# A change to a kernel

A Trainium2 kernel in raw Bass. Each change is traced through the code before it is run; then its result is given, and at the end why.

## The inputs

From the reference program:

~~~python
D_MODEL = 1024
BATCH = 1
SEQ = 256
DEPTH = 2
HEAD_DIM = 64
BLOCK = 128
LRU_WIDTH = D_MODEL // 2
LRU_BLOCKS = 8
LRU_BLOCK = LRU_WIDTH // LRU_BLOCKS
CONV_WIDTH = 4
LRU_C = 8.0
FOX_HEADS = (D_MODEL // 2) // HEAD_DIM
DIL_HEADS = (D_MODEL // 2) // HEAD_DIM
DIL_PATTERN = ((128, 1), (512, 4), (2048, 16))
SWA_Q_HEADS = (D_MODEL // 2) // HEAD_DIM
SWA_KV_HEADS = 2
SWA_WINDOW = 128
MEM_LEN = 256
XA_HEADS = 4
XA_HEAD_DIM = D_MODEL // XA_HEADS
D_FF = 4 * D_MODEL
ROPE_THETA = 10000.0
EPS = 1e-6
N_EVEN = (DEPTH + 1) // 2
N_ODD = DEPTH // 2
FOX_W = FOX_HEADS * HEAD_DIM
DIL_W = DIL_HEADS * HEAD_DIM
SWA_QW = SWA_Q_HEADS * HEAD_DIM
SWA_KW = SWA_KV_HEADS * HEAD_DIM
AB_IN = 2 * LRU_WIDTH + 3 * FOX_W + FOX_HEADS
AB_MIX = LRU_WIDTH + FOX_W
CD_IN = 3 * DIL_W + SWA_QW + 2 * SWA_KW
CD_MIX = DIL_W + SWA_QW
DEPTH_2 = 1
GRID_W = 64
N_Q_HEADS = 8
N_KV_HEADS = 2
ATTN_WIDTH = N_Q_HEADS * HEAD_DIM
KV_WIDTH = N_KV_HEADS * HEAD_DIM
Q_BLOCK = 128
DN_HEADS = 8
def setup_inputs(seed=0):
    out = dict(first_inputs(seed))
    for name, value in second_inputs(seed + 1).items():
        if name != "x":
            out[name + "_2"] = value
    return out
def setup_inputs(seed=0):
    import zlib
    import numpy as np
    out = dict(_drawn_inputs(seed))
    spreads = {}
    factors = {'lru_b_a': 8.0,
     'lru_b_i': 3.425,
     'cd_sink': 8.0,
     'xa_norm': 3.073,
     'b_ada_2': 5.005,
     'norm1_w_2': 3.358,
     'q_norm_w_2': 8.0,
     'k_norm_w_2': 8.0,
     'dn_norm_w_2': 7.719,
     'norm2_w_2': 3.332}
    for name, (base, spread) in spreads.items():
        noise = np.random.default_rng([zlib.crc32(name.encode()), seed]).standard_normal(out[name].shape)
        drawn = base * np.exp(spread * noise) if base else spread * noise
        out[name] = __import__('jax').numpy.asarray(drawn.astype(out[name].dtype))
    for name, factor in factors.items():
        out[name] = (out[name] * factor).astype(out[name].dtype)
    return out
~~~

## The kernel

This version passes the check below. Parts that the changes do not touch are left out, as marked.

~~~python
import itertools
import math
from contextlib import ExitStack
import numpy as np
import concourse.bass as bass
from concourse import mybir
F32 = mybir.dt.float32
ALU = mybir.AluOpType
ACT = mybir.ActivationFunctionType
AX = mybir.AxisListType
P = 128
S = 256
D = 1024
DC = D // P
# ... lines 15 to 27 left out
COLS = {}
NCOL = 0
for _name, _n in (("ab_norm", 8), ("cd_norm", 8), ("xa_norm0", 8), ("xa_norm1", 8),
                  ("mem_norm0", 8), ("mem_norm1", 8), ("mlp_norm0", 8), ("mlp_norm1", 8),
                  ("final_norm", 8), ("norm1", 8), ("norm2", 8), ("conv_w", 16), ("conv_b", 4),
# ... lines 33 to 37 left out
CONS = {}
NCON = 0
for _name, _n in (("ones", P), ("eps", 1), ("ident", P), ("rot2", P),
# ... lines 41 to 45 left out
def constants():
    c = np.zeros((P, NCON), np.float32)
    def put(name, a):
        at, n = CONS[name]
        a = np.asarray(a, np.float32).reshape(a.shape[0], -1)
        c[:a.shape[0], at:at + n] = a
    i = np.arange(P)
    put("ident", np.eye(P))
    put("ones", np.ones((P, P)))
# ... lines 55 to 93 left out
def dense_units(a):
# ... lines 95 to 106 left out
    for layer in range(2):
# ... lines 108 to 118 left out
        for i, (c, r) in enumerate(itertools.product(range(0, D, 512), range(0, FF, D))):
# ... lines 120 to 136 left out
def program(nc, a, out, plan):
    ctx = ExitStack()
    with ctx:
        def sb(name, n):
            return ctx.enter_context(nc.sbuf_tensor(name, [P, n], F32))
        def sem(name):
            return ctx.enter_context(nc.semaphore(name))
        ring = sb("ring", SLOTS * UNIT)
# ... lines 145 to 151 stand in the diff
            if len(shape) == 2:
                return v.rearrange("p (a b) -> p a b", a=shape[0])
            if len(shape) == 3:
                return v.rearrange("p (a b c) -> p a b c", a=shape[0], b=shape[1])
            return v
        def col(name, i=0, n=1):
            at = COLS[name][0] + i
            return cols[:, at:at + n]
        def con(name, *shape):
            return view(cons, CONS[name][0], *(shape or (CONS[name][1],)))
        ident, ones, eps = con("ident"), con("ones"), con("eps")
# ... lines 163 to 166 left out
        xT, hT, memT = view(xTt, 0, DC, S), view(hTt, 0, DC, S), view(side, 0, DC, S)
        qT, kT, vt, yT = (view(arena, 2048 * i, *((2, 1024) if i == 2 else (DC, S))) for i in range(4))
        pr2, pr, pT = view(arena, 8192, 4, 2, S), view(arena, 9216, 2, 2, S), view(arena, 10240, 2, 512)
        sq, epsm = view(arena, 8192, DC, S), view(more, 1152, P)
        up, uc = view(side, 0, 4, 259), view(side, 1040, 4, S)
        gt = view(arena, 6144, 4, S)
        lru_w = view(lru_w_, 0, 8, P)
        l_r, l_i, l_a = view(side, 0, 4, S), view(arena, 8192, 4, S), view(arena, 9216, 4, S)
# ... lines 175 to 179 left out
        hid, hrelu = view(arena, 0, FC, S), view(more, 0, 2, 512)
# ... lines 181 to 183 left out
        uz = [more[:, S * i:S * (i + 1)] for i in range(4)]
# ... lines 185 to 187 left out
        vh = [view(arena, 11264 + 512 * i, 4, P) for i in range(3)] + [view(more, 0, 4, P)]
        quarters = [more[:, S * i:S * (i + 1)] for i in range(4)]
        cv, cp = view(arena, 0, 12, S), view(arena, 8192, 12, 260)
        dz = view(arena, 6144, 4, S)
        tA, tB = view(arena, 7168, 4, S), view(arena, 8192, 4, S)
        cth, dzt = view(arena, 5120, 4, S), view(more, 0, 4, S)
        gq, gk, gv = view(side, 0, 4, S), view(arena, 3072, 2, S), view(arena, 3584, 2, P)
        ra2, rb2 = view(arena, 4096, 2, S), view(arena, 4608, 2, S)
        gaT, d_o = view(side, 1024, 4, S), view(side, 0, 4, S)
# ... lines 197 to 204 left out
        d_vf, d_vs, d_v2 = view(more, 0, 2, 8, HD), view(arena, 7168, 2, 8, HD), view(arena, 8192, 2, 8, HD)
# ... lines 206 to 208 left out
        rw = [more[0:NE, S * i:S * (i + 1)] for i in range(4)]
        Ph, Pq = view(arena, 10240, 2, 512), view(side, 1024, 2, 2 * P)
        tg, hg = view(side, 0, 2, S), view(side, 512, 2, S)
        hgT, yq, PGq = view(side, 1536, 2, 2, P), view(arena, 11264, 2, S), view(arena, 11776, 2, S)
        sat = [0]
        def small(*shape):
            v = view(sml, sat[0], *shape)
            sat[0] += math.prod(shape)
            return v
        hba, hbi, c4 = small(4), small(4), small(4)
        sp_t = [small(4) for _ in range(4)]
        nmx, den, es, mxr = small(2, 2), small(2, 2), small(2, 2), small(2, 2)
        csil, modc, g1s, g2s, wq8, hgt1 = small(8), small(48), small(8), small(8), small(1), small(8)
        beta, gl, gct, ekd = small(2, NE), small(2, NE), small(2, NE), small(2, NE)
        sp_a = [small(2, NE) for _ in range(4)]
        alog = small(NE)
# ... lines 225 to 230 stand in the diff
        GATES_AT = plan[2]
        NDENSE = len(units)
        NU = 6
        LSLOT, ASLOT, TSLOT, GSLOT, R0, R1 = ((GATES_AT - SLOTS + i) % SLOTS for i in range(SLOTS))
# ... lines 235 to 241 left out
        def halves_at(i):
            if i == SLOTS + 2:
                return (arena, 8192), (cons, LATE)
            t, at = slot_at(i)
            return (t, at), (t, at + UNIT // 2)
        def slot_ap(u):
            w, nr, ncol = units[u]
            if u >= NDENSE:
                return [t[:, at:at + UNIT // 2] for t, at in halves_at(slot_of[u])]
            t, at = slot_at(slot_of[u])
            return t[:, at:at + (nr // P) * ncol].rearrange("p (c n) -> p c n", n=ncol)
# ... lines 253 to 265 left out
        hs_ready = sem("h_scaled")
        vw_ready, vh_ready, vp_ready, v_ready = sem("value_weights_summed"), sem("memory_summed"), sem("value_copied"), sem("values")
        ws_ready, q_copied, q_ready = sem("weights_and_rows_summed"), sem("first_product_copied"), sem("quarters")
        norm_sq, h_ready = sem("norm_squares"), sem("h_ready")
        sum_ready, raw_ready, raw_act = sem("squares_summed"), sem("raw_rows"), sem("raw_rows_scalar")
# ... lines 271 to 282 left out
        cin_ready, cv_ready, cvt_ready, cvs_ready = sem("conv_in"), sem("convolved"), sem("conv_tanh"), sem("conv_silu")
        l2_sq, l2_ready = sem("head_squares"), sem("head_normed")
        ba_th, g_ready, gc_ready, gx_ready = sem("beta_tanh"), sem("log_decay"), sem("cumulated"), sem("decay_rate")
        dd_ready, dec_ready, er_ready = sem("decay_diff"), sem("decay_exp"), sem("decay_row_exp")
        kg_ready, kd_ready, ekd_ready, ekx_ready = sem("decayed_kq"), sem("decayed_k_rows"), sem("tile_decay"), sem("tile_exp")
# ... lines 288 to 293 stand in the diff
        fin_dve, fin_act = sem("result_chunks_vector"), sem("result_chunks_scalar")
        last_part = [sem(f"last_unit_part{i}_loaded") for i in range(4)]
        dve_step, act_step = sem("dve_step"), sem("act_step")
        blocks_out, blocks_in, inv_out = sem("blocks_stored"), sem("blocks_loaded"), sem("inverses_stored")
# ... lines 298 to 316 left out
        FINISHED = (0, 1, 2, 3, 6, 7, 4, 5)
# ... lines 318 to 322 left out
        def sum_count(layer, i, which):
            return 4 * (7 * layer + i - 1) + SUMS_OF_UP.get(i, ("s1", "s2", "s3", "s4")).index(which) + 1
        def hid_count(layer, i):
            return 30 * layer + 2 + 4 * i
        def wide_sum(k):
            return wsum[2][:, k, :] if k < 3 else rs[:, :]
        NORMS = ("ab", "mem", "xa0", "mlp0", "cd", "xa1", "mlp1", "final", "n1", "n2")
        SUMMED = ("mem", "xa0", "mlp0", "cd", "xa1", "mlp1", "final")
        FOLDED = ("mlp0", "cd", "mlp1")
        def raw(k):
            return (lru_w_, rtp)[k // 4][:, S * (k % 4):S * (k % 4) + S]
# ... lines 334 to 339 left out
        def copied(eng, *names):
            for name in names:
                b, _, use = fillings[name]
                eng.wait_ge(freed[b], use)
# ... lines 344 to 353 left out
        def _(pe):
            at, bank, hs = [0], [0], [0]
            def fill(name, b=None):
                if b is None:
                    b = bank[0]
                    bank[0] = (b + 1) % 4
                if taken[b]:
                    pe.wait_ge(freed[b], taken[b])
                taken[b] += 1
                fillings[name] = (b, None, taken[b])
                return pb[:, b, :]
            def mark(ins, name, complete=True, u=None):
                b, _, use = fillings[name]
                marks[b] += 1
                ins.then_inc(filled[b], 1)
                if complete:
                    fillings[name] = (b, marks[b], use)
                if u is not None:
                    unit_read[u] = (b, marks[b])
            def take():
                while at[0] in ada_units:
                    at[0] += 1
                u = at[0]
                at[0] += 1
                if u < len(units) - 1:
                    pe.wait_ge(loaded[slot_of[u]], (32 if slot_of[u] == SLOTS + 2 else 16) * nth[u])
                return slot_ap(u), u
            def mm(o, l, r, st, sp):
                return nc.tensor.matmul(o, l, r, start=st, stop=sp)
# ... lines 383 to 386 left out
            def columns(tag, rhs, kc=DC, ready=None, middle=None, banks=(None, None), order=None):
                w, u = take()
                nt = w.shape[2] // P
                for b in range(0, nt, 2):
                    ps = fill(f"{tag}{b // 2}", banks[b // 2])
                    for j in range(2):
                        for i, k in enumerate(order or range(kc)):
                            if ready is not None and b == 0 and j == 0:
                                ready(i)
                            last = mm(ps[:, j * S:(j + 1) * S], w[:, k, (b + j) * P:(b + j + 1) * P],
                                      rhs(k) if callable(rhs) else rhs[:, k, :], i == 0, i == kc - 1)
                    mark(last, f"{tag}{b // 2}", u=u if b + 2 >= nt else None)
                    if b == 0 and middle is not None:
                        middle()
            def raw_columns(tag, norm_tag):
                n = FOLDED.index(norm_tag)
                def ready(i):
                    if norm_tag == "cd":
                        pe.wait_ge(raw_act, 4 + i + 1)
                    elif i % 2 == 0:
# ... lines 407 to 409 left out
                columns(tag, raw, ready=ready, middle=lambda: norm_of_sum(norm_tag),
                        order=FINISHED if norm_tag == "cd" else None, banks=(4, 5))
            def norm_of_sum(tag, squares_=sq, b=None):
                ps = fill(f"norm_{tag}", b)
                pe.wait_ge(sum_ready, SUMMED.index(tag) + 1)
                mark(mm(ps[:, 0:S], ones, squares_[:, 0, :], True, True), f"norm_{tag}")
# ... lines 416 to 422 left out
            def twice(tag, w):
                for g in range(2):
                    ps = fill(f"{tag}{g}")
                    for k in range(DC):
                        last = mm(ps[:, 0:S], w[:, k, g * P:(g + 1) * P], hT[:, k, :], k == 0, k == DC - 1)
                    mark(last, f"{tag}{g}")
            def norm(tag, sq=sq):
                ps = fill(f"norm_{tag}")
                for c in range(DC):
                    pe.wait_ge(norm_sq, 8 * NORMS.index(tag) + c + 1)
# ... lines 433 to 696 left out
            def cross(layer):
                columns(f"xk{layer}_0_", raw, ready=lambda k: pe.wait_ge(mn_ready, 9 * layer + k + 1), banks=(5, 6))
                norm_of_sum(f"xa{layer}")
                columns(f"xk{layer}_1_", raw)
                for i in range(2):
# ... lines 702 to 711 left out
                    for n, (j, l, r, sums, weights) in enumerate((((0, 0), "11", "11", 0, 0), ((3, 1), "12", "21", 0, 0),
# ... lines 713 to 715 left out
                        if sums:
                            pe.wait_ge(vh_ready, 4 * layer + sums)
# ... lines 718 to 727 left out
                columns(f"xq{layer}_0_", hT, ready=ready)
# ... lines 729 to 733 left out
                columns(f"xq{layer}_1_", hT, middle=first_scores)
# ... lines 735 to 742 left out
                project(7, final=True)
            def up_columns(layer, i, ready):
                w, u = take()
# ... lines 746 to 752 left out
                rhs = {"1": hT[:, HALF[0], TOK[0]], "5": ut[0], "6": ut[1], "7": ut[2], "4": ut[3],
                       "2": hT[:, HALF[1], TOK[0]], "3": hT[:, HALF[1], TOK[1]]}
                for x in "1567423":
# ... lines 756 to 761 left out
                    if i == 1 and x in "5674":
                        pe.wait_ge(ut_ready, 4 * layer + "5674".index(x) + 1)
# ... lines 764 to 777 left out
            def mlp(layer):
                up_unit[layer, 0] = at[0]
# ... lines 780 to 784 left out
                for i in range(8):
                    side_, g = divmod(i, 4)
                    w, u = take()
# ... lines 788 to 823 left out
            def turned(*rs):
                for r in rs:
# ... lines 826 to 830 left out
            columns("cd_kc", hT, ready=ready)
            turned(0, 1)
            w, u = take()
            rows("cd_vc", hT, w, u, 0, 512)
            turned(2, 3)
            columns("cd_qd", hT)
            w, u = take()
            twice("cd_kd", w)
            turned(4, 5)
            rows("cd_vd", hT, w, u, 2 * P, P)
# ... lines 841 to 844 left out
                pe.wait_ge(rot_ready, 7)
            paired(CD, {"dil": dil_ready, "swa": swa_ready}, between_cd, lambda: open_projection("cdo"),
                   {"dil": ("cd_vc0", "cd_vc1"), "swa": ("cd_vd0", "cd_vd1")})
            copied(pe, *outs("swa"))
# ... lines 849 to 863 stand in the diff
                for k in range(DC):
                    if t == 0:
# ... lines 866 to 872 stand in the diff
            ps = fill("gc")
            for t in range(TT):
                for d in range(2):
                    mm(ps[:, 16 * t + 8 * d:16 * t + 8 * d + 8], cum[:, d, :], gl[:, t, 8 * d:8 * d + 8], True, True)
                last = mm(ps[:, 32 + 16 * t:48 + 16 * t], ones, gl[:, t, :], True, True)
            mark(last, "gc")
            def head_sums(tag, chunks, b=None):
                ps = fill(f"{tag}_sum", b)
                for i, (c, sq_, count) in enumerate(chunks):
# ... lines 882 to 896 left out
            w, u = take()
            twice("ak", w)
            head_spread("l2", (2, 3, 0, 1), rs[0:16, :], 1)
            rows("av", hT, w, u, 2 * P, P)
# ... lines 901 to 916 left out
            for i, tag in enumerate(("dv", "dz")):
                w, u = take()
                for c in range(4):
# ... lines 920 to 923 left out
                    for k in range(DC):
                        last = mm(ps[:, j * S:(j + 1) * S], w[:, k, c * P:(c + 1) * P], hT[:, k, :], k == 0, k == DC - 1)
# ... lines 926 to 947 left out
            def one(b, rows_, at, n, l, r):
                return mm(pb[rows_, b, at:at + n], l, r, True, True)
# ... lines 950 to 1071 left out
            columns("wo0_", sga, ready=lambda k: pe.wait_ge(mg_ready, k // 2 + 1))
# ... lines 1073 to 1088 left out
            pe.wait_ge(sum_ready, len(SUMMED) + 1)
            token_sums(0)
            route(range(6, 8))
            pe.wait_ge(norm_sq, 8 * NORMS.index("n2") + 8)
# ... lines 1093 to 1134 left out
        def full(eng, name):
            b, m, _ = fillings[name]
            eng.wait_ge(filled[b], m)
            return pb[:, b, :], freed[b]
        def pairs(ps):
# ... lines 1140 to 1143 left out
        def _(sp):
# ... lines 1145 to 1168 left out
            sp.dma_start(xT, a["xT"].rearrange("(c p) t -> p c t", p=P)).then_inc(x_in, 16)
            sp.wait_ge(x_in, 16)
            for u in range(len(units)):
# ... lines 1172 to 1199 left out
                t, at = slot_at(slot_of[u])
                n = nr // P * ncol
                if u < len(units) - 1:
                    sp.dma_start(t[:, at:at + n], w[:, 0:n]).then_inc(loaded[slot_of[u]], 16)
                else:
                    for i in range(4):
                        part = slice(i * UNIT // 4, (i + 1) * UNIT // 4)
                        sp.dma_start(t[:, at:at + UNIT][:, part], w[:, part]).then_inc(last_part[i], 16)
# ... lines 1208 to 1214 left out
            for i in range(2):
                sp.wait_ge(fin_dve, i + 1)
                sp.wait_ge(fin_act, i + 1)
                sp.dma_start(out.rearrange("(c p) t -> p c t", p=P)[:, 4 * i:4 * i + 4, :], xT[:, 4 * i:4 * i + 4, :]).then_inc(out_sent, 16)
            sp.wait_ge(out_sent, 32)
        @block.gpsimd
        def _(pool):
# ... lines 1222 to 1225 left out
            for c in range(DC):
                nc.gpsimd.tensor_scalar(raw(c), memT[:, c, :], col("mem_norm1", c), None, ALU.mult).then_inc(mn_ready, 1)
# ... lines 1228 to 1261 left out
        def _(act):
            def fn(o, i, f, **kw):
                return nc.scalar.activation(o, i, f, **kw)
            steps = [0]
            def link(ins):
                steps[0] += 1
                ins.then_inc(act_step, 1)
                act.wait_ge(act_step, steps[0])
            def copy(name, dst, src=lambda ps: ps, scale=1.0):
                ps, free = full(act, name)
                fn(dst, src(ps), ACT.Copy, scale=scale).then_inc(free, 1)
            def squares(src, names=None, signal=None, base=0, dst=sq):
                for c in range(DC):
# ... lines 1275 to 1278 left out
                    fn(dst[:, c, :], src[:, c, :], ACT.Square).then_inc(norm_sq, 1)
            def pair_squares(tag, gain=None):
                for i in range(4):
                    copied(act, f"{tag}{i // 2}_{i % 2}")
                    if gain is not None:
                        fn(raw(2 * i + 1), xT[:, 2 * i + 1, :], ACT.Copy, scale=gain(2 * i + 1)).then_inc(raw_act, 1)
                    fn(sq[:, 2 * i:2 * i + 2, :], xT[:, 2 * i:2 * i + 2, :], ACT.Square).then_inc(norm_sq, 2)
            def root(tag):
                ps, free = full(act, f"norm_{tag}")
                fn(rt[:, :], ps[:, 0:S], ACT.Sqrt, scale=1.0 / D, bias=eps).then_inc(free, 1)
# ... lines 1289 to 1291 left out
            def shift(at):
                for c in range(DC):
                    shifted[0] += 1
                    act.wait_ge(hs_ready, shifted[0])
                    fn(hT[:, c, :], hT[:, c, :], ACT.Identity, bias=modc[:, at + c:at + c + 1]).then_inc(h_ready, 1)
# ... lines 1297 to 1299 left out
            def gates(n):
                ps, free = full(act, f"sg{n // 2}_{n % 2}")
                dst = (sga, sgd)[n // 4]
                fn(dst[:, 2 * (n % 4):2 * (n % 4) + 2, :], pairs(ps), ACT.Tanh, scale=0.5).then_inc(free, 1)
# ... lines 1304 to 1363 left out
            fn(csil, col("c", 0, 8), ACT.Tanh, scale=0.5).then_inc(c_tanh, 1)
            act.wait_ge(pads, 1)
            for i in range(2):
                copy(f"ab_u{i}", up[:, 2 * i:2 * i + 2, 3:3 + S], pairs)
            act.wait_ge(sp_abs, 2)
            fn(fz[1], fz[0], ACT.Exp, scale=-1.0).then_inc(sp_exp, 1)
            for i in range(2):
                copy(f"ab_gate{i}", gt[:, 2 * i:2 * i + 2, :], pairs)
            act.wait_ge(hb_ready, 1)
            for c in range(4):
                ps, free = full(act, f"lr{c}")
                fn(l_r[:, c, :], ps[:, 0:S], ACT.Tanh, scale=0.5, bias=hba[:, c:c + 1])
                fn(l_i[:, c, :], ps[:, S:2 * S], ACT.Tanh, scale=0.5, bias=hbi[:, c:c + 1]).then_inc(free, 1)
            copy("ab_q0", qT[:, 0:2, :], pairs, 0.125)
# ... lines 1378 to 1382 left out
            copy("ab_q1", qT[:, 2:4, :], pairs, 0.125)
# ... lines 1384 to 1386 left out
            for i in range(2):
                copy(f"ab_k{i}", kT[:, 2 * i:2 * i + 2, :], pairs)
            for t in range(TT):
                copy(f"ab_v{t}", vt[:, t, 0:512])
            def mem_squares(i):
                if i in (1, 2):
                    act.wait_ge(mem_in, 16)
                    c = 4 * i - 4
                    fn(hT[:, c:c + 4, :], memT[:, c:c + 4, :], ACT.Square).then_inc(norm_sq, 4)
            paired(FOX, lambda c: yT[:, 4 + c, :], mem_squares)
            def cross(layer, added):
                if layer == 0:
                    root("mem")
                pair_squares(added)
                for j in range(2):
                    copy(f"xk{layer}_0_{j}", kT[:, 2 * j:2 * j + 2, :], pairs)
                root(f"xa{layer}")
                for j in range(2):
                    copy(f"xk{layer}_1_{j}", kT[:, 4 + 2 * j:6 + 2 * j, :], pairs)
# ... lines 1406 to 1409 left out
                def copy_q(i):
                    copy(f"xq{layer}_{i // 2}_{i % 2}", qT[:, 2 * i:2 * i + 2, :], pairs, 1.0 / 16)
# ... lines 1412 to 1414 left out
            def up_squares(layer, i):
# ... lines 1416 to 1428 left out
                def square(z, f, t):
                    fn(hid[:, 4 * i + 2 * f:4 * i + 2 * f + 2, TOK[t]], pairs(z), ACT.Square).then_inc(hid_ready, 1)
# ... lines 1431 to 1444 left out
            def mlp(layer):
                pair_squares(f"xo{layer}_", lambda c: col(f"mlp_norm{layer}", c))
                root(f"mlp{layer}")
                for n in range(2):
                    copied(act, f"up{layer}_0_{n}")
                    fn(hid[:, 2 * n:2 * n + 2, :], pairs(hrelu[:, n, :]), ACT.Square).then_inc(hid_ready, 1)
                for i in range(1, 8):
                    up_squares(layer, i)
                for i in range(2):
# ... lines 1454 to 1459 left out
                    for c in FINISHED[4 * i:4 * i + 4]:
                        copied(act, f"dn{layer}_{c // 4}_{c % 4}")
                        if layer == 0:
                            fn(raw(c), xT[:, c, :], ACT.Copy, scale=col("cd_norm", c)).then_inc(raw_act, 1)
                            fn(sq[:, c, :], xT[:, c, :], ACT.Square).then_inc(norm_sq, 1)
                        else:
                            fn(sq[:, c, :], xT[:, c, :], ACT.Square)
                            fn(raw(c), xT[:, c, :], ACT.Square, scale=col("final_norm", c)).then_inc(norm_sq, 2)
            cross(0, "abo")
            mlp(0)
            root("cd")
            for i in range(2):
                copy(f"cd_kc{i}", zr[:, 4 + 2 * i:6 + 2 * i, :], pairs)
            for t in range(TT):
                copy(f"cd_vc{t}", vt[:, t, 0:512])
            for i in range(2):
                copy(f"cd_qd{i}", zr[:, 8 + 2 * i:10 + 2 * i, :], pairs, 0.125)
# ... lines 1477 to 1483 left out
            ps, free = full(act, "norm_n1")
            fn(rt[:, :], ps[:, 0:S], ACT.Sqrt, scale=1.0 / D, bias=eps2).then_inc(free, 1)
            ps, free = full(act, "norm_final")
            fn(raw(1), ps[:, 0:S], ACT.Sqrt, scale=1.0 / D, bias=eps).then_inc(free, 1)
# ... lines 1488 to 1490 left out
            def head_root(tag, dst, scale):
                ps, free = full(act, f"{tag}_sum")
                fn(dst, ps[0:16, 0:S], ACT.Sqrt, scale=scale, bias=eps[0:16, :]).then_inc(free, 1)
            def silu_tanh(g):
                act.wait_ge(cv_ready, 4 * (g + 1))
                fn(cth, cv[:, (4, 0, 8)[g]:(4, 0, 8)[g] + 4, :], ACT.Tanh, scale=0.5).then_inc(cvt_ready, 1)
# ... lines 1497 to 1504 stand in the diff
            silu_tanh(0)
            copy("dq0", cp[:, 0:2, 2:2 + S], pairs)
            act.wait_ge(cvs_ready, 1)
            for r in range(2):
                head_squares(sqk[:, 2 * r:2 * r + 2, :], cv[:, 4 + 2 * r:6 + 2 * r, :])
            copy("dq1", cp[:, 2:4, 2:2 + S], pairs)
            copy("aq0", gq[:, 0:2, :], pairs)
# ... lines 1512 to 1515 left out
            copy("aq1", gq[:, 2:4, :], pairs)
# ... lines 1517 to 1519 left out
            head_root("l2", rt[0:16, :], 0.25)
# ... lines 1521 to 1528 left out
            for h in range(8):
# ... lines 1530 to 1537 left out
                if h in (1, 3):
                    copy(f"dv{h // 2}", cp[:, 7 + h:9 + h, 2:2 + S], pairs)
                if h in (5, 7):
                    i = h // 2 - 2
                    ps, _ = full(act, f"dz{i}")
                    fn(dzt[:, 2 * i:2 * i + 2, :], pairs(ps), ACT.Tanh, scale=0.5).then_inc(dzt_ready, 1)
# ... lines 1544 to 1570 left out
            for b in range(2):
                for e in range(2):
                    copy(f"do{e}{b}", d_o[half(e), 2 * b:2 * b + 2, :], lambda ps: pairs(ps[half(e), :]))
# ... lines 1574 to 1576 left out
            head_root("on", rt[0:16, :], 1.0 / HD)
            squares(xT, residual("wo"))
            ps, _ = full(act, "router")
            fn(root_tok, ps[:, 32:34], ACT.Sqrt, scale=1.0 / D, bias=eps).then_inc(rt_root, 1)
            fn(warm, eps, ACT.Exp)
            act.wait_ge(rt_mx, 1)
            for t in range(TT):
                ins = fn(aff[:, t, :], logits[:, t, :], ACT.Exp, bias=nmx[:, 0, t:t + 1],
# ... lines 1585 to 1589 left out
            def gathered(g, i):
                ps, free = full(act, f"xe{g}{i}")
                for c in range(4):
                    k = 4 * i + c
                    ins = fn(xe[i][:, c, g % 2 * P:(g % 2 + 1) * P], ps[:, c * P:(c + 1) * P], ACT.Identity, bias=modc[:, 24 + k:25 + k])
                ins.then_inc(free, 1)
            gathered(0, 0)
            for e in range(NE):
# ... lines 1598 to 1603 left out
                if e == 0:
                    copy("gt2_rows", rs[:, :], lambda ps: ps[:, 0:S])
            for i in (1, 3):
                ps, _ = full(act, f"sum{i}")
                fn(xT[:, 2 * i:2 * i + 2, :], pairs(ps), ACT.Copy).then_inc(fin_act, 1)
        @block.vector
        def _(dve):
            V = nc.vector
            steps = [0]
            def link(ins):
                steps[0] += 1
                ins.then_inc(dve_step, 1)
                dve.wait_ge(dve_step, steps[0])
            def invert(tag):
                copied(dve, f"norm_{tag}")
                link(V.reciprocal(rs[:, :], rt[:, :]))
            def by_rstd(n):
                return rs[:, :].unsqueeze(1).broadcast_to([P, n, S])
            def norm(tag, gain, dst=None, signal=None):
                invert(tag)
                for c in range(DC):
                    V.scalar_tensor_tensor((hT if dst is None else dst)[:, c, :], xT[:, c, :], gain(c), rs[:, :],
                                           ALU.mult, ALU.mult).then_inc(h_ready if signal is None else signal, 1)
            def shifted_norm(tag, gain):
                invert(tag)
                for c in range(DC):
                    V.scalar_tensor_tensor(hT[:, c, :], xT[:, c, :], gain[:, c:c + 1], rs[:, :], ALU.mult, ALU.mult
                                           ).then_inc(hs_ready, 1)
            def add(tag, gain=None):
                for i in range(4):
                    name = f"{tag}{i // 2}_{i % 2}"
                    ps, free = full(dve, name)
                    V.tensor_tensor(xT[:, 2 * i:2 * i + 2, :], xT[:, 2 * i:2 * i + 2, :], pairs(ps), ALU.add).then_inc(free, 1)
                    if gain is not None:
                        copied(dve, name)
                        V.tensor_scalar(raw(2 * i), xT[:, 2 * i, :], gain(2 * i), None, ALU.mult).then_inc(raw_ready, 1)
            def sum_pairs(tag):
                base = 8 * NORMS.index(tag)
                for i in range(1, 4):
                    dve.wait_ge(norm_sq, base + 2 * i + 2)
                    link(V.tensor_tensor(sq[:, 0:2, :], sq[:, 0:2, :], sq[:, 2 * i:2 * i + 2, :], ALU.add))
                V.tensor_tensor(sq[:, 0, :], sq[:, 0, :], sq[:, 1, :], ALU.add).then_inc(sum_ready, 1)
# ... lines 1646 to 1686 left out
            def attention(stage, between=None):
                h0, heads = FIRST_HEAD[stage], HEADS[stage]
                def row_max(h):
                    n = h0 + h
                    ps, free = full(dve, f"s{n}")
                    V.tensor_reduce(nmx[:, n % 2, :], pairs(ps), AX.X, ALU.max, negate=True).then_inc(mx_ready, 1)
# ... lines 1693 to 1708 left out
            V.memset(epsm, EPS).then_inc(filler_ready, 1)
# ... lines 1710 to 1715 left out
            V.tensor_scalar(hbi, col("b_i", 0, 4), 0.5, None, ALU.mult).then_inc(hb_ready, 1)
# ... lines 1717 to 1724 left out
            V.tensor_scalar(fz[3], ps[0:8, 0:S], col("fox_b")[0:8, :], -1.0, ALU.add, ALU.mult).then_inc(free, 1)
# ... lines 1726 to 1763 left out
            def sum_memory():
                dve.wait_ge(norm_sq, 8 * NORMS.index("mem") + 8)
                link(V.tensor_tensor(hT[:, 0:4, :], hT[:, 0:4, :], hT[:, 4:8, :], ALU.add))
                link(V.tensor_tensor(hT[:, 0:2, :], hT[:, 0:2, :], hT[:, 2:4, :], ALU.add))
                V.tensor_tensor(hT[:, 0, :], hT[:, 0, :], hT[:, 1, :], ALU.add).then_inc(sum_ready, 1)
            paired(FOX, sum_memory)
            invert("mem")
            for c in range(DC):
                V.scalar_tensor_tensor(raw(c), memT[:, c, :], col("mem_norm0", c), rs[:, :], ALU.mult, ALU.mult).then_inc(mn_ready, 1)
# ... lines 1773 to 1818 left out
            def collect_values(layer, i):
# ... lines 1820 to 1834 left out
                for j, b in enumerate(banks):
                    V.memset(spare[:, j:j + 1], 0.0).then_inc(freed[b], 1)
            def weigh_modulation(i, f):
# ... lines 1838 to 1843 left out
                ins = V.tensor_tensor_reduce(out=w, in0=w, in1=c_row, scale=1.0, scalar=col("b_ada", 4 * i + f), op0=ALU.mult,
                                             op1=ALU.add, accum_out=modc[:, 4 * i + f:4 * i + f + 1])
# ... lines 1846 to 1850 left out
            def rectify(layer, n):
                ps, free = full(dve, f"up{layer}_0_{n}")
                V.scalar_tensor_tensor(pairs(hrelu[:, n, :]), pairs(ps), 0.0, by_rstd(2), ALU.max, ALU.mult).then_inc(free, 1)
# ... lines 1854 to 1857 left out
            def up_sum(layer, i, which):
# ... lines 1859 to 1866 left out
                elif which == "s2":
# ... lines 1868 to 1871 left out
                elif which == "s3":
# ... lines 1873 to 1878 left out
            def up_row_sum(layer, j):
                b11, b12, b21, b22 = (hT[:, HALF[a_], TOK[b_]] for a_ in range(2) for b_ in range(2))
# ... lines 1881 to 1883 left out
                elif j == 1:
# ... lines 1885 to 1887 left out
                elif j == 2:
# ... lines 1889 to 1904 left out
            def mlp(layer):
# ... lines 1906 to 1908 left out
                norm(f"mlp{layer}", lambda c: col(f"mlp_norm{layer}", c))
# ... lines 1910 to 1934 left out
                if layer:
                    dve.wait_ge(ada_ready, 12)
                    link(V.scalar_tensor_tensor(g1s, modc[:, 8:16], 1.0, col("norm1", 0, 8), ALU.add, ALU.mult))
                    V.tensor_tensor(gg, g1s, col("final_norm", 0, 8), ALU.mult)
# ... lines 1939 to 1942 left out
                for at, c in enumerate(FINISHED):
                    if at == 4:
                        prepare(layer, 7)
                        collect(layer, 1)
                    name = f"dn{layer}_{c // 4}_{c % 4}"
                    ps, free = full(dve, name)
                    V.tensor_tensor(xT[:, c, :], xT[:, c, :], ps[:, 0:S], ALU.add).then_inc(free, 1)
# ... lines 1950 to 1957 stand in the diff
                step = 8 * (8 * layer + i)
                def used(n):
                    if i:
                        b, m = product_done[layer, i - 1, n]
# ... lines 1962 to 1987 left out
            def collect(layer, i):
# ... lines 1989 to 2004 left out
                for j, b in enumerate(banks):
                    V.memset(spare[:, j:j + 1], 0.0).then_inc(freed[b], 1)
            def add_both(at):
                c = FINISHED[at]
                dve.wait_ge(norm_sq, 8 * NORMS.index("final") + 2 * at + 2)
                for first_, other in ((sq[:, 0, :], sq[:, c, :]), (raw(0), raw(c))):
                    ins = V.tensor_tensor(first_, first_, other, ALU.add)
                    if at < DC - 2:
                        link(ins)
                if at == DC - 2:
                    ins.then_inc(sum_ready, 1)
            def add_square(at):
                c = FINISHED[at]
                dve.wait_ge(norm_sq, 8 * NORMS.index("cd") + at + 1)
                ins = V.tensor_tensor(sq[:, 0, :], sq[:, 0, :], sq[:, c, :], ALU.add)
                if at < DC - 1:
                    link(ins)
                else:
                    ins.then_inc(sum_ready, 1)
            def rotate(name, z, dst, cs, sn, ta, tb):
# ... lines 2025 to 2027 left out
                V.tensor_tensor(tb, pairs(ps), both(sn), ALU.mult).then_inc(free, 1)
# ... lines 2029 to 2033 left out
            norm("cd", lambda c: col("cd_norm", c))
            for i in range(2):
                ps, free = full(dve, f"cd_qc{i}")
                V.scalar_tensor_tensor(zr[:, 2 * i:2 * i + 2, :], pairs(ps), 0.125, by_rstd(2), ALU.mult, ALU.mult
# ... lines 2038 to 2043 left out
            paired(CD)
            add("cdo")
            cross(1)
            mlp(1)
            copied(dve, "norm_n1")
            link(V.reciprocal(rs[:, :], rt[:, :]))
            for c in range(DC):
                V.scalar_tensor_tensor(hT[:, c, :], xT[:, c, :], gg[:, c:c + 1], rs[:, :], ALU.mult, ALU.mult).then_inc(hs_ready, 1)
# ... lines 2052 to 2063 stand in the diff
                                                 ALU.mult, ALU.add)
                    if j < 4:
                        link(ins)
                ins.then_inc(cv_ready, 1)
            def silu(g):
# ... lines 2069 to 2071 left out
            def head_inverse(tag, dst, src_):
                copied(dve, f"{tag}_sum")
                V.reciprocal(dst, src_).then_inc(inv_ready, 1)
            ps, free = full(dve, "ba")
            dve.wait_ge(ba_th, 1)
            for t in range(TT):
                ins = V.tensor_tensor(sp_a[3][:, t, :], ps[:, 32 * t + 16:32 * t + 32], col("dt_bias", 0, NE), ALU.add)
# ... lines 2079 to 2101 left out
            head_inverse("l2", rs[0:16, :], rt[0:16, :])
            for r in (2, 3, 0, 1):
                ps, free = full(dve, f"l2{r}")
                z = cv[:, 2 * r:2 * r + 2, :]
                V.scalar_tensor_tensor(z, z, 0.0625 if r < 2 else 0.5, pairs(ps), ALU.mult, ALU.mult).then_inc(free, 1)
# ... lines 2107 to 2132 left out
            for i in range(2):
                ps, free = full(dve, f"dz{i}")
                dve.wait_ge(dzt_ready, i + 1)
                V.scalar_tensor_tensor(dz[:, 2 * i:2 * i + 2, :], dzt[:, 2 * i:2 * i + 2, :], 1.0, pairs(ps),
                                       ALU.add, ALU.mult).then_inc(free, 1)
            head_inverse("qn", QINV, QROOT)
            for r in range(3):
                ps, free = full(dve, f"qn{r}")
                z = PAIRS[r]
                V.scalar_tensor_tensor(z, z, wq8 if r < 2 else col("k_norm"), pairs(ps), ALU.mult, ALU.mult).then_inc(free, 1)
# ... lines 2143 to 2214 left out
            for r in range(2):
                ps, free = full(dve, f"on{r}")
                o = d_o[:, 2 * r:2 * r + 2, :]
                V.scalar_tensor_tensor(o, o, col("dn_norm"), pairs(ps), ALU.mult, ALU.mult).then_inc(free, 1)
# ... lines 2219 to 2221 left out
            for tag, dst in (("au", sga), ("du", sgd)):
                for b in range(4):
# ... lines 2224 to 2227 left out
                    V.scalar_tensor_tensor(z, z, 1.0, pairs(ps), ALU.add, ALU.mult).then_inc(free, 1)
# ... lines 2229 to 2231 left out
            for i in range(4):
# ... lines 2233 to 2239 left out
                for c in (2 * i, 2 * i + 1):
                    V.tensor_scalar(hT[:, c, :], xT[:, c, :], g2s[:, c:c + 1], None, ALU.mult).then_inc(h_ready, 1)
                if i < 3:
                    dve.wait_ge(norm_sq, 8 * NORMS.index("n2") + 2 * i + 2)
                    if i:
                        link(V.tensor_tensor(sq[:, 0:2, :], sq[:, 0:2, :], sq[:, 2 * i:2 * i + 2, :], ALU.add))
                    if i == 2:
                        V.tensor_tensor(sq[:, 0, :], sq[:, 0, :], sq[:, 1, :], ALU.add).then_inc(sum_ready, 1)
# ... lines 2248 to 2289 left out
            for e in range(NE):
# ... lines 2291 to 2304 left out
                V.tensor_tensor(yq[:, e % 2, :], ps[:, 0:S], rs[:, :], ALU.mult).then_inc(free, 1)
            for i in (0, 2):
                ps, _ = full(dve, f"sum{i}")
                V.tensor_copy(xT[:, 2 * i:2 * i + 2, :], pairs(ps)).then_inc(fin_dve, 1)
# ... lines 2309 to 2372 left out
~~~

## The check

Each version is built for the chip and then run in the instruction-level simulator with its race detector on. The run must end, and the outputs must be finite and agree with the reference within bounds. A version can fail by a data race, a semaphore race, a deadlock, NaN or inf, wrong values, a read of memory that it has not written, or a refusal by the build. The simulator fills memory that was never written with NaN and refuses most reads of bytes that still belong to an earlier tile. The race detector takes semaphore waits and drains, with what follows from them, as order. Queue order serves between TensorE's matmuls and transposes, except in the row-tile case below; on another engine it does not order a compute instruction's write after an earlier compute instruction's read, whatever the distance. It also counts as data races, when nothing orders them, two engines on one PSUM bank and 32-partition quadrant, reads included; two matmuls from different row tiles of one tiling mode into one bank and quadrant; and two Pool instructions in which different Q7 cores both read or both write the same 16 partitions, the cores being counted from each operand's start partition. A wait on an engine's compute instruction covers its earlier compute instructions. Most reads of SBUF or PSUM bytes last written under another tensor's name are refused, padding included.

## Change 1, to the kernel above

~~~diff
--- before.py
+++ after.py
@@ -145,7 +145,7 @@
         xTt, hTt, side = sb("xT", DC * S), sb("hT", DC * S), sb("side", 2080)
         cols, cons, small_w = sb("cols", NCOL), sb("cons", NCON), sb("small_w", 64 + 256 + 128)
         arena, lru_w_, rtp = sb("arena", 13104), sb("lru_w", 1024), sb("root_pairs", 1024)
-        more, rt, rs, sml = sb("more", 1280), sb("root", S), sb("rstd", S), sb("sml", 836)
+        more, rt, rs, sml = sb("more", 1280), sb("root", S), sb("rstd", S), sb("sml", 840)
         pb = ctx.enter_context(nc.psum_tensor("pb", [P, 8, 512], F32))
         def view(t, at, *shape):
             v = t[:, at:at + math.prod(shape)]
@@ -225,6 +225,8 @@
         betaF, betaS = small(2, 4, 2), small(2, 4, 2)
         aff, selc, raff = small(2, NE), small(2, NE), small(2)
         top8, warm, eps2, gg, spare = small(8), small(1), small(1), small(8), small(4)
+        dk_shift = small(4)
+        raw_n1 = view(side, 0, DC, 260)[:, :, 0:S + 1]
         shifts_rt, sh_rows, logits, root_tok, rstd_tok = small(NE), small(NE), small(2, NE), small(2), small(2)
         units = [(a["w_dense"][u], *size) for u, size in enumerate(plan[0])]
         ada_units = plan[1]
@@ -288,6 +290,7 @@
         dn_ready, dzt_ready = sem("delta_gated"), sem("dz_tanh")
         mg_ready = sem("merged")
         rt_mx, rt_e, aff_ready = sem("router_max"), sem("router_exp"), sem("affinity")
+        raw_n1_ready, dk_scaled = sem("raw_rows_and_shift"), sem("dk_scaled")
         rt_root, sh_ready = sem("token_root"), sem("shift_times_router")
         sel_ready, P_ready, PG_ready = sem("selection"), sem("one_hot"), sem("one_hot_gated")
         eth_ready, eg_ready, hg_ready = sem("expert_tanh"), sem("expert_gate"), sem("expert_hidden")
@@ -849,15 +852,26 @@
             project(7, final=True)
             cross(1)
             mlp(1)
-            sums = [fill("norm_final"), fill("norm_n1")]
-            pe.wait_ge(sum_ready, SUMMED.index("final") + 1)
-            mm(sums[0][:, 0:S], ones, sq[:, 0, :], True, False)
-            mm(sums[1][:, 0:S], ones, raw(0), True, False)
-            mm(sums[1][:, 0:S], epsm, sq[:, 0, :], False, False)
-            pe.wait_ge(norm_sq, 8 * NORMS.index("final") + 16)
-            mm(sums[1][:, 0:S], ones, raw(FINISHED[7]), False, False)
-            mark(mm(sums[1][:, 0:S], epsm, sq[:, FINISHED[7], :], False, True), "norm_n1")
-            mark(mm(sums[0][:, 0:S], ones, sq[:, FINISHED[7], :], False, True), "norm_final")
+            def norms_of_last():
+                sums = [fill("norm_final"), fill("norm_n1")]
+                pe.wait_ge(sum_ready, SUMMED.index("final") + 1)
+                mm(sums[0][:, 0:S], ones, sq[:, 0, :], True, False)
+                mm(sums[1][:, 0:S], ones, raw(0), True, False)
+                mm(sums[1][:, 0:S], epsm, sq[:, 0, :], False, False)
+                pe.wait_ge(norm_sq, 8 * NORMS.index("final") + 16)
+                mm(sums[1][:, 0:S], ones, raw(FINISHED[7]), False, False)
+                mark(mm(sums[1][:, 0:S], epsm, sq[:, FINISHED[7], :], False, True), "norm_n1")
+                mark(mm(sums[0][:, 0:S], ones, sq[:, FINISHED[7], :], False, True), "norm_final")
+            w, u = take()
+            for f in range(4):
+                ps = fill(f"dk{f}", 4 + f)
+                for i, k in enumerate(FINISHED):
+                    if f == 0:
+                        pe.wait_ge(raw_n1_ready, i + 1)
+                    last = mm(ps[:, 0:S + 1], w[:, k, f * P:(f + 1) * P], raw_n1[:, k, :], i == 0, i == DC - 1)
+                mark(last, f"dk{f}", u=u if f == 3 else None)
+                if f == 1:
+                    norms_of_last()
             ready = chunk_wait(h_ready)
             ps = fill("ba")
             for t in range(TT):
@@ -866,7 +880,6 @@
                         ready(k)
                     last = mm(ps[:, 32 * t:32 * t + 32], hT[:, k, t * P:(t + 1) * P], w_ba[:, k, :], k == 0, k == DC - 1)
             mark(last, "ba")
-            columns("dk", hT)
             columns("dq", hT)
             columns("aq", hT)
             pe.wait_ge(g_ready, 1)
@@ -1497,8 +1510,11 @@
             ps, _ = full(act, "ba")
             fn(beta, ps[:, 0:64].rearrange("p (t n) -> p t n", t=2)[:, :, 0:NE], ACT.Tanh, scale=0.5).then_inc(ba_th, 1)
             act.wait_ge(pads, 2)
-            for i in range(2):
-                copy(f"dk{i}", cp[:, 4 + 2 * i:6 + 2 * i, 2:2 + S], pairs)
+            for f in range(4):
+                act.wait_ge(dk_scaled, f + 1)
+                _, free = full(act, f"dk{f}")
+                z = cp[:, 4 + f, 2:2 + S]
+                fn(z, z, ACT.Identity, bias=dk_shift[:, f:f + 1]).then_inc(free, 1)
             act.wait_ge(sp_abs, 3)
             fn(sp_a[1], sp_a[0], ACT.Exp, scale=-1.0).then_inc(sp_exp, 1)
             fn(alog, col("a_log", 0, NE), ACT.Exp).then_inc(sp_exp, 1)
@@ -1950,8 +1966,16 @@
                     if layer == 0:
                         if at > 1:
                             add_square(at - 1)
-                    elif at > 1:
+                        continue
+                    copied(dve, name)
+                    if at == 0:
+                        V.tensor_copy(raw_n1[:, :, S], modc[:, 0:8])
+                    V.tensor_scalar(raw_n1[:, c, 0:S], xT[:, c, :], gg[:, c:c + 1], None, ALU.mult).then_inc(raw_n1_ready, 1)
+                    if 1 < at < 4:
                         add_both(at - 1)
+                if layer:
+                    for at in range(3, 7):
+                        add_both(at)
             def prepare(layer, i):
                 u, g = down_unit[layer, i], i % 4
                 w, h = slot_ap(u), hid[:, 8 * g:8 * g + 8, :]
@@ -2052,12 +2076,15 @@
             copied(dve, "norm_final")
             V.memset(cp[:, :, 0:2], 0.0)
             V.memset(cp[:, :, 2 + S:4 + S], 0.0).then_inc(pads, 1)
-            dve.wait_ge(hs_ready, 8)
-            link(V.reciprocal(rs[:, :], raw(1)))
+            for f in range(4):
+                ps, _ = full(dve, f"dk{f}")
+                V.tensor_copy(dk_shift[:, f:f + 1], ps[:, S:S + 1])
+                V.tensor_tensor(cp[:, 4 + f, 2:2 + S], ps[:, 0:S], rs[:, :], ALU.mult).then_inc(dk_scaled, 1)
+            link(V.reciprocal(raw(1), raw(1)))
             for c in range(DC):
-                V.scalar_tensor_tensor(xT[:, c, :], xT[:, c, :], col("final_norm", c), rs[:, :], ALU.mult, ALU.mult)
+                V.scalar_tensor_tensor(xT[:, c, :], xT[:, c, :], col("final_norm", c), raw(1), ALU.mult, ALU.mult)
             def convolve(c):
-                copied(dve, ("dq0", "dq1", "dk0", "dk1", "dv0", "dv1")[c // 2])
+                copied(dve, f"dk{c - 4}" if 4 <= c < 8 else ("dq0", "dq1", "", "", "dv0", "dv1")[c // 2])
                 link(V.tensor_scalar(cv[:, c, :], cp[:, c, 0:S], col("conv2_w", c), None, ALU.mult))
                 for j in range(1, 5):
                     ins = V.scalar_tensor_tensor(cv[:, c, :], cp[:, c, j:j + S], col("conv2_w", 12 * j + c), cv[:, c, :],
~~~

### Trace

1. The hunks, in order.
   - `sml` grows from 836 to 840 columns.
   - `dk_shift = small(4)` is new. `raw_n1` is a view of `side`: 8 rows of pitch 260, of which 257 are used.
   - Semaphores `raw_n1_ready` and `dk_scaled` are new.
   - PE: the final sums move into `norms_of_last()`. The dk product now runs on `raw_n1` in banks 4 to 7 with N=257, and the sums run after f=1. `columns("dk", hT)` goes.
   - ACT: dk copies become in-place Identity with bias `dk_shift`.
   - DVE in `mlp`: chunks are scaled into `raw_n1`, and `add_both` is moved.
   - DVE after n1: `hs_ready` wait goes, dk rows are scaled by `rs`, and the reciprocal is in place in `raw(1)`. `convolve` waits per chunk.

2. Shapes and space. `view(side, 0, DC, 260)` takes 8*260 = 2080 columns, exactly `side`. Row 7 ends its used part at 1820+257 = 2077. `small` gains 4 columns and `sml` gains 4. One product uses 257 fp32 = 1028 bytes, inside a 2048-byte bank. VectorE reads PSUM and writes SBUF, and ScalarE works in SBUF, so all operands are legal.

3. Is the algebra right? The old path gave W^T(x*gg*rs + shift). The new one gives W^T(gg*x) in columns 0..255 and W^T(shift) in column 256, since `raw_n1[:, :, S]` receives `modc[:, 0:8]`. Then DVE multiplies by `rs`, which is per token and equal on all partitions, and ACT adds `dk_shift[:, f:f+1]`, one value per output row. Output chunk f is `w[:, k, f*P:(f+1)*P]` and goes to `cp[:, 4+f]`, the old place of dk. The values agree.

4. Who writes the inputs of `raw_n1`? DVE waits `ada_ready` 12, links `g1s`, then writes `gg` without a link. Does the first read of `gg` follow its completion? At at=0 the add on `xT` increments `free`, and `copied(dve, name)` waits for that increment. The add comes after the `gg` write on DVE, and a wait covers earlier instructions. The same wait settles the `xT` read-after-write. For `modc[:, 0:8]`, the passing code's next read of the same table, `modc[:, 8:16]`, stands behind the same `ada_ready` wait; the accumulating writes are earlier DVE work.

5. Count `raw_n1_ready`. FINISHED is 0,1,2,3,6,7,4,5. DVE increments once per position, and PE at i waits i+1: i=0 waits 1 for row 0, i=4 waits 5 for row 6, i=7 waits 8 for row 5. The column-256 copy precedes increment 1 on DVE, so wait 1 covers it. Columns 257 to 259 are never read.

6. Could `side` still be in use? `memT` is read by Pool for `raw(c)` with `mn_ready`. In `cross(1)` PE waits for 9+k+1, and DVE later waits for PE results, which orders those reads before `raw_n1`. The views `up`, `l_r`, `gq`, `tg` and `d_o` belong to other phases. Whether a view in the omitted lines puts `ut` or `wsum` in `side` during `mlp(1)` is not printed, but `side` must keep `memT` through `mlp(0)` for the layer-1 scaling, so buffers shared by both MLP layers cannot live there. Afterwards, `gq` is written by ACT after `aq0` is filled, and PE issues that after every dk product. Matmuls finish in program order, so this closes.

7. `add_both` count. Before: at=2..7 called 1..6. Now at=2,3 call 1,2, and the tail calls 3,4,5,6. Position 6 still increments `sum_ready` to 7. Layer 0 keeps `add_square(at-1)` for at=2..7 and then continues. The waits 2*at+2 are supplied by ACT, which needs only the dn adds.

8. Is there a cycle? PE fills bank 4 once `freed[4]` reaches its earlier uses, then dk0 needs only DVE's loop. dk1 follows, then the norms wait for `sum_ready` 7 and squares 16, which need neither dk nor any later PE work. ACT takes n1 and final; DVE gets `rs`, then waits for dk0. PE goes on to dk2 and dk3 in banks 6 and 7 without waiting for DVE's dk reads. ACT needs `ba`, whose inputs are DVE's `hs_ready` scaling and ACT's shift, both earlier on their queues. No cycle.

9. Default banks. Before, from the norms at b: b, b+1, ba b+2, dk0 b+3, dk1 b, dq0 b+1, dq1 b+2, aq0 b+3, aq1 b, gc b+1. Now: dq0 b+3, dq1 b, aq0 b+1, aq1 b+2, gc b+3. In both, gc reuses dq0's bank. Everything later moves by two banks modulo four. `fill` recounts `taken`, so data stay guarded; whether a later explicit bank in the omitted lines meets this shift badly is not printed.

10. PSUM and `cp`. DVE reads bank 4+f and increments `dk_scaled` to f+1. ACT waits for it and only then increments `freed`, so both DVE reads precede any refill. ACT reads `cp` and `dk_shift` behind that wait. `convolve(4..7)` waits for freed dk0..dk3, after Identity; other chunks still get dq0, dq1, dv0, dv1.
   Does DVE's write of `cp[:, 4+f]` (arena from 9232) hit `sq` (8192 to 10240) while PE reads it? DVE stands behind `copied(dve, "norm_final")`, whose mark is on the last matmul of the sums. Closed.

11. The removed wait `hs_ready` 8 protected DVE's own reads of `xT` and `rs` before they were overwritten. `rs` is no longer overwritten there. `xT` is: is the write ordered after the h scaling reads? `link(V.reciprocal(raw(1), raw(1)))` waits `dve_step`, which covers all earlier DVE instructions. ACT's square reads of `xT` reach PE by `norm_sq` +16 and DVE by norm_final.
   `raw(1)` was written by ACT before `norm_final` was freed. It is `lru_w_` columns 256 to 511, while PE's reads are of `raw(0)` and `raw(5)`. Its eight reads now extend later; ACT's printed writes nearby go to small tables, `cp` and `cth`, and `sqk` waits for `cvs_ready`, later DVE work.

12. The weight unit. `take()` still yields dk's unit first after `mlp(1)`, since `ba` takes none. `unit_read` is recorded at f=3 on bank 7, after the last read, so SP's reuse of the slot is guarded. The sums use banks separate from dk, so their start flags clear nothing of it.

13. Weighing: every printed hazard closes. The riskiest new access is the `raw_n1` write into `side` during `mlp(1)`, supported by the `mn_ready` chain and by `memT` occupying `side` through the first MLP. The shifted banks against unprinted explicit ones remain a smaller doubt. The forecast is a pass.

Verdict before the run: it passes the check (chance of passing: 79 in 100).

### Result

The version passed the check. It also gave the right result on a Trainium2 chip.

## Why change 1 passed

A near version failed with a data race:

~~~text
RaceCondition: Single-core race (core 0)
WRITE(arena) without proper synchronization with prior op READ(arena) which is PE instruction #2627, but this WRITE is only synchronized with PE instructions through #2626.
Prior Instruction I-3507 :  PE Matmult out=[dt.float32@pb_set+1024:[[4096, 128], [1, 256]]] in=[dt.float32@arena_set+9472:[[13104, 128], [1, 256]], dt.float32@cons_set:[[3745, 128], [1, 128]]] start_tensor_calc=False stop_tensor_calc=True tile_size=(128, 128) tile_position=(0, 0)  update:S[bank_filled2]++1
Current Instruction I-9794 : DVE Memset out=[dt.float32@arena_set+8192:[[13104, 128], [260, 12], [1, 2]]] mode=Const constant=0 
~~~

From that version to this one:

~~~diff
--- before.py
+++ after.py
@@ -2074,4 +2074,5 @@
             for c in range(DC):
                 V.scalar_tensor_tensor(hT[:, c, :], xT[:, c, :], gg[:, c:c + 1], rs[:, :], ALU.mult, ALU.mult).then_inc(hs_ready, 1)
+            copied(dve, "norm_final")
             V.memset(cp[:, :, 0:2], 0.0)
             V.memset(cp[:, :, 2 + S:4 + S], 0.0).then_inc(pads, 1)
@@ -2080,5 +2081,4 @@
                 V.tensor_copy(dk_shift[:, f:f + 1], ps[:, S:S + 1])
                 V.tensor_tensor(cp[:, 4 + f, 2:2 + S], ps[:, 0:S], rs[:, :], ALU.mult).then_inc(dk_scaled, 1)
-            copied(dve, "norm_final")
             link(V.reciprocal(raw(1), raw(1)))
             for c in range(DC):
~~~

The tightest place is the reuse of `arena` just after the last norm sums. `cp` starts at 8192 with row pitch 260, and `sq` covers 8192 to 10239. `cp[:, :, 0:2]` in row 5 is at 9492 and 9493, inside `sq[:, FINISHED[7], :]`, chunk 5, at 9472 to 9727. The last matmul of `norms_of_last` reads that chunk, writes bank 2 and carries the `norm_final` mark.

`copied(dve, "norm_final")` stands before the first `V.memset`. It waits for ACT's `freed` increment, and ACT first waits for that mark, so the read has finished.

The near version had this wait after the dk loop. There DVE had waited only for `norm_n1`, whose mark is the matmul before. The message shows this: DVE was synchronised through PE #2626, while #2627 reads `arena_set+9472`, and the Memset at `arena_set+8192` had nothing behind it. The later dk waits come after the memset and cannot protect it. The kernel before the change already had the wait in the right place.

The deciding rule, from the check's text and the message, is that a write needs a semaphore wait covering another engine's earlier read. The Trainium skill's page "Trainium Architecture — The Big Picture" says likewise that engines synchronise only through semaphores. The near version on a chip: not run.

The trace in hindsight. The forecast was right. Step 10 decided it: it asked whether DVE's `cp` writes could meet PE's reads of `sq`, and closed this with `copied(dve, "norm_final")` and the mark on the last matmul. It framed the question on `cp[:, 4+f]`, though the first write behind the wait is the memset that raced in the near version. Step 13 ranked the `side` write as riskiest instead.

Steps 6 and 9 rested partly on left-out lines: other views in `side`, and later explicit banks against the shift by two. The pass settles both for the simulator. The correct chip result agrees, but does not prove the absence of a rare race. Step 4's account of the `modc` writes also leaned on partly printed code.

To carry over. When a buffer is reused under another view after a group of matmuls, check that the wait before the first write, padding memsets included, covers the last matmul reading it; a wait on the mark one matmul earlier does not.
